# A change to a kernel

A Trainium2 kernel in raw Bass. Each change is traced through the code before it is run; then its result is given, and at the end why.

## The inputs

From the reference program:

~~~python
D_MODEL = 1024
BATCH = 1
SEQ = 512
DEPTH = 1
DN_HEADS = 8
DN_HEAD_DIM = 128
DN_WIDTH = DN_HEADS * DN_HEAD_DIM
CONV_K = 5
CHUNK = 64
MLA_HEADS = 8
Q_LORA = 512
KV_LORA = 256
NOPE_DIM = 128
ROPE_DIM = 64
V_DIM = 128
QK_DIM = NOPE_DIM + ROPE_DIM
MLA_WIDTH = MLA_HEADS * V_DIM
ROPE_THETA = 10000.0
Q_BLOCK = 128
N_EXPERTS = 16
CAPACITY_FACTOR = 2
D_EXPERT = 1024
N_BRANCHES = 2
N_MOD = 6
EPS = 1e-6
IN_SPLITS = (3 * DN_WIDTH,
             DN_WIDTH,
             2 * DN_HEADS,
             2 * DN_HEADS,
             Q_LORA,
             KV_LORA,
             ROPE_DIM,
             N_BRANCHES * D_MODEL)
N_IN = sum(IN_SPLITS)
DEPTH_2 = 2
MIX_WIDTH = D_MODEL
CONV_A_WIDTH = MIX_WIDTH // 4
DIFF_WIDTH = MIX_WIDTH // 2
CONF_WIDTH = MIX_WIDTH - CONV_A_WIDTH - DIFF_WIDTH
N_DIFF_HEADS = 4
DIFF_HEAD_DIM = DIFF_WIDTH // (2 * N_DIFF_HEADS)
DIFF_V_DIM = 2 * DIFF_HEAD_DIM
SHORT_CONV_K = 3
CONF_CONV_K = 31
RMS_EPS = 1e-6
LN_EPS = 1e-5
def setup_inputs(seed=0):
    out = dict(first_inputs(seed))
    for name, value in second_inputs(seed + 1).items():
        if name != "x":
            out[name + "_2"] = value
    return out
def setup_inputs(seed=0):
    import zlib
    import numpy as np
    out = dict(_drawn_inputs(seed))
    spreads = {}
    factors = {'g_mix': 3.314,
     'dn_o_gain': 3.682,
     'q_gain': 8.0,
     'kv_gain': 4.433,
     'g_ffn': 3.352,
     'glu_b_2': 6.726,
     'conf_dw_b_2': 3.529,
     'conf_ln_g_2': 6.58,
     'conf_ln_b_2': 7.772,
     'lam_k1_2': 4.737,
     'lam_k2_2': 8.0,
     'diff_subln_g_2': 4.528,
     'ffn_norm_g_2': 3.172,
     'final_norm_g_2': 2.824}
    for name, (base, spread) in spreads.items():
        noise = np.random.default_rng([zlib.crc32(name.encode()), seed]).standard_normal(out[name].shape)
        drawn = base * np.exp(spread * noise) if base else spread * noise
        out[name] = __import__('jax').numpy.asarray(drawn.astype(out[name].dtype))
    for name, factor in factors.items():
        out[name] = (out[name] * factor).astype(out[name].dtype)
    return out
~~~

## The kernel

This version passes the check below. Parts that the changes do not touch are left out, as marked.

~~~python
from contextlib import ExitStack
import numpy as np
import concourse.bass as bass
from concourse import mybir
F32 = mybir.dt.float32
I32 = mybir.dt.int32
F32R = mybir.dt.float32r
ALU = mybir.AluOpType
ACT = mybir.ActivationFunctionType
AX_X = mybir.AxisListType.X
P = 128
SEQ, DM = 512, 1024
TT = SEQ // P
KD = DM // P
EPS, LN_EPS = 1e-6, 1e-5
HEADS, HD = 8, 128
CONV_K = 5
NOPE, ROPE, VD = 128, 64, 128
QK = NOPE + ROPE
# ... lines 20 to 22 left out
LAYERS = 2
FB = 2816 // P
CONF_K = 31
# ... lines 26 to 30 left out
RING = 8
RAW = 4
# ... lines 33 to 37 left out
PER_PAIR, PER_LAYER = 24, 48
N_LAYER = N_EXPERT + PAIRS * PER_PAIR
M_IN, M_OUT, M_UP = 0, 11, 15
M_DOWN = M_UP + FB
C_B, C_CQ, C_CKV, C_KR, C_GATES = 4096, 4128, 4640, 4896, 4960
R_C, R_BMOD, R_GMIX, R_GFFN, R_QG, R_KVG, R_OG, R_A = 0, 8, 56, 64, 72, 76, 78, 79
L_MIX, L_FFN, L_GLU, L_DWB, L_LNG, L_LNB, L_SC, L_SUB, L_DW, L_ROWS = 0, 8, 16, 20, 22, 24, 26, 32, 33, 95
def build(nc, A, out):
    ctx = ExitStack()
    sems = {}
    def sem(name):
        if name not in sems:
            sems[name] = ctx.enter_context(nc.semaphore(name))
        return sems[name]
    with ctx:
        base = nc.sbuf_base + (-nc.sbuf_base) % 64
        top = nc.sbuf_usable_end
        def at(name, offset, shape, dt=F32):
            return nc.alloc_sbuf_tensor_at(name, shape, dt, offset=base + offset)
        class Region:
            def __init__(self, start, end):
                self.pos, self.end = start, end
            def __call__(self, name, shape, dt=F32):
                t = at(name, self.pos, shape, dt)
                self.pos += 4 * int(np.prod(shape[1:]))
                self.pos += (-self.pos) % 32
                assert self.pos <= self.end, (name, self.pos, self.end)
                return t
        everything = Region(0, (top - base) // 64 * 64)
        ring = [everything(f"ring{i}", [P, 2048]) for i in range(RING)]
        x = everything("x", [P, TT, DM])
        HT_AT = everything.pos
        hT = everything("hT", [P, KD, SEQ])
        XN_AT = everything.pos
        xn = everything("xn", [P, TT, DM])
        XN_END = everything.pos
        ident = everything("ident", [P, P])
        cols_a = everything("cols_a", [P, R_A])
        cols_l = everything("cols_l", [P, L_ROWS])
# ... lines 77 to 79 left out
        mod_g2 = everything("mod_g2", [P, KD])
        silu_c = everything("silu_c", [P, KD])
        silu_cb = everything("silu_cb", [P, KD, 32])
        quarter_col = everything("quarter_col", [P, 1])
        GT2_AT = everything.pos
# ... lines 85 to 91 stand in the diff
        eps_col = everything("eps_col", [P, 2])
        ss = everything("ss", [P, 16])
        rms = everything("rms", [P, 16])
        rstd = everything("rstd", [P, 16])
        ARENA, ARENA_END = everything.pos, everything.end
        bank = [ctx.enter_context(nc.psum_tensor(f"bank{i}", [P, 512], F32)) for i in range(8)]
# ... lines 98 to 104 left out
        HEADW_AT = r.pos
# ... lines 106 to 144 left out
        sr = Region(HEADW_AT + 16384, ARENA_END)
# ... lines 146 to 184 left out
        part = r("part", [P, 2, 2, SEQ])
# ... lines 186 to 216 left out
        lam_s = r("lam_s", [P, 4])
        lam_i = r("lam_i", [P, 2])
        lam_c = r("lam_c", [P, LAYERS, 2])
        lam_p = r("lam_p", [P, 2, 64])
        causal = r("causal", [P, P])
        ones = r("ones", [P, P])
        upd3 = r("upd3", [P, 2])
        ln_rs = r("ln_rs", [P, SEQ])
        conv_acc = r("conv_acc", [P, 2, SEQ])
# ... lines 226 to 228 left out
        yT_hi = at("yT_hi", XN_AT, [P, KD, SEQ], F32R)
        ffn_hi = at("ffn_hi", XN_AT, [P, 2, 2, SEQ], F32R)
        ffn_lo = at("ffn_lo", XN_AT + 8192, [P, 2, 2, SEQ], F32R)
        raw = [ring[(N_LAYER + i) % RING] for i in range(RAW)]
        w_hi, w_lo = [], []
# ... lines 234 to 237 left out
        r = Region(ARENA, ARENA + 4 * FB * SEQ)
        glu = r("glu", [P, 2, 30 + SEQ])
        conf = r("conf", [P, 2, SEQ])
        prod = r("prod", [P, 2, 2 + SEQ])
        q2T = r("q2T", [P, 4, SEQ])
# ... lines 243 to 260 stand in the diff
        hi_ready, lo_ready, parts_used = sem("hi_ready"), sem("lo_ready"), sem("parts_used")
        ONCE = {
            "vector_steps": (
# ... lines 264 to 266 left out
            "tensor_steps": (
                "rows_turned", "mod1_sums", "mod1_done", "small_done", "gc_done", "latent_done", "gate1_done",
                "gate2_done", "kr_done", "mod2_turned", "router_done", "aff_turned", "slot_turned"
# ... lines 270 to 276 stand in the diff
            ),
        }
        step = {name: sem(engine) for engine, names in ONCE.items() for name in names}
        step_count = {name: i + 1 for names in ONCE.values() for i, name in enumerate(names)}
        def reached(eng, name):
            eng.wait_ge(step[name], step_count[name])
        EACH_TURN = {
# ... lines 284 to 299 left out
                "gate_done", "up_done", "down_done",
            ),
            "layer_tensor": (
# ... lines 303 to 312 stand in the diff
        turn_place = {name: (len(names), i + 1) for names in EACH_TURN.values() for i, name in enumerate(names)}
        def in_turn(eng, name, turn):
            per_turn, place = turn_place[name]
            eng.wait_ge(once_a_turn[name], turn * per_turn + place)
# ... lines 317 to 319 left out
        def parts_ready(eng, m, l):
            eng.wait_ge(lo_ready, l * PER_LAYER + RAW + m + 1)
        def parts_free(eng, m, l):
            eng.wait_ge(parts_used, l * PER_LAYER + m + 1)
        def split_k(w, m):
            return w[m % 2][:, :].rearrange("p (k n) -> p k n", k=KD)
# ... lines 326 to 331 left out
        def kcols(w, c0, n):
            return w[:, c0:c0 + n].rearrange("(k p) n -> p k n", p=P)
# ... lines 334 to 336 left out
        def _(sp):
# ... lines 338 to 397 left out
            with sp.Fori(0, PAIRS) as pair:
                n = N_EXPERT
                for w in (A["w_gate"][0], A["w_up"][0], A["w_down"][0]):
                    for j in range(4):
                        for a in range(2):
                            src = w[bass.ds(pair * 2 + a, 1), j * 256:(j + 1) * 256, :].rearrange("e (k p) n -> p (e k) n", p=P)
                            load(n, wide(n), src, pair, PER_PAIR)
                            n += 1
            def load_raw(m, src, l, chunks=1):
                if chunks:
# ... lines 408 to 430 stand in the diff
            for t in range(TT):
                sp.wait_ge(sem("y_ready"), t + 1)
                sp.dma_start(out[0, t * P:(t + 1) * P, :], x[:, t, :]).then_inc(sem("stored"), 16)
            sp.wait_ge(sem("stored"), 16 * TT)
        @block.gpsimd
        def _(pool):
# ... lines 437 to 447 left out
            for i in range(7):
                s = 1 << i
                blk = level_blk[:, i, :].rearrange("p (b s) -> p b s", s=s)
# ... lines 451 to 517 left out
            pool.wait_ge(chunk_used, N_LAYER - RING + RAW)
            pool.sem_inc(lo_ready, RAW)
            pool.wait_ge(sem("x_ready"), 2)
            pool.memset(causal[:], 0.0)
            pool.memset(ones[:], 1.0)
            pool.drain()
# ... lines 524 to 533 stand in the diff
                return act.activation(dst, src, ACT.Copy)
            def flat(ap):
                return ap.rearrange("(r p) -> r p", p=P)
            def row_rms(scratch, t):
                act.activation(scratch[:, t, :], x[:, t, :], ACT.Square, accum_out=ss[:, t:t + 1])
                act.drain()
                act.activation(rms[:, t:t + 1], ss[:, t:t + 1], ACT.Sqrt, scale=1.0 / DM, bias=eps_col[:, 0:1]).then_inc(sem("rms_ready"), 1)
# ... lines 541 to 730 left out
            def gathered(n):
                act.wait_ge(sem("gather_done"), n)
                for k in range(4, 8):
                    last = act.activation(xeT[:, k, :], bank[5][:, (k - 4) * P:(k - 3) * P], ACT.Identity,
                                          scale=mod_g2[:, k:k + 1], bias=mod_sh2[:, k:k + 1])
                last.then_inc(sem("xeT_act"), 1)
            gathered(1)
            with act.Fori(0, PAIRS) as pair:
                in_turn(act, "gate_done", pair)
                for hf in range(2):
                    act.activation(hid[:, hf * 512:(hf + 1) * 512], bank[hf][:], ACT.Silu).then_inc(sem("silu_hid"), 1)
# ... lines 742 to 745 left out
                copy(ye[:, bass.ds(pair, 1), 0:512].rearrange("p a n -> p (a n)"), bank[6][:]).then_inc(sem("ye_act"), 1)
            for t in range(TT):
# ... lines 748 to 753 stand in the diff
                copy(w_hi[m % 2][:], raw[m % RAW][:]).then_inc(hi_ready, 1)
            def turned_hi(n, gain):
                for k in range(KD):
                    act.wait_ge(sem("turned"), (n + 2) * KD + k + 1)
                    act.activation(hT_hi[:, k, :], bank[4 + k % 4][:], ACT.Copy, scale=gain(k)).then_inc(sem("hT_hi_ready"), 1)
            def split_hid(j):
                act.wait_ge(sem("ffn_hid"), l * FB + 2 * j + 2)
                parts_free(act, M_DOWN + j, l)
                copy(ffn_hi[:, j % 2], ffn_hT[:, 2 * j:2 * j + 2, :]).then_inc(sem("ffn_hi_ready"), 1)
            with act.Fori(0, LAYERS) as l:
# ... lines 764 to 777 left out
                for j, name in enumerate(("lam_q1_2", "lam_k1_2", "lam_q2_2", "lam_k2_2")):
                    act.dma_start(lam_in[:, j, :], A[name][bass.ds(l, 1)].to_broadcast([P, 64])).then_inc(sem("rows_l_in"), 16)
                norm_sums(l * 2 + 3)
                in_turn(act, "cols_l_ready", l)
                turned_hi(l * 2, lambda k: cols_l[:, L_MIX + k:L_MIX + k + 1])
# ... lines 783 to 812 stand in the diff
                        j = (n % 2) * 2 + m
                        act.wait_ge(sem("nmax2_ready"), l * 32 + 2 * n + m + 1)
                        act.activation(p2[:, j, 0:w], bank[j][:, 0:w], ACT.Exp, bias=nmax2[:, j:j + 1],
                                       accum_out=psum2[:, j:j + 1]).then_inc(sem("exp2_done"), 1)
# ... lines 817 to 856 stand in the diff
                turned_hi(l * 2 + 1, lambda k: cols_l[:, L_FFN + k:L_FFN + k + 1])
                for j in range(FB // 2):
                    split(M_UP + 2 * j + 2)
                    for f in range(2 * j, 2 * j + 2):
                        act.wait_ge(sem("ffn_gate"), l * FB + f + 1)
# ... lines 862 to 872 left out
        def _(pe):
# ... lines 874 to 1255 left out
            def mm3(dst, a, b, start, stop, before=False):
                first = mm(dst, a[0], b[0], start=start, stop=False)
                if before:
                    first.then_inc(parts_used, 1)
                mm(dst, a[0], b[1], start=False, stop=False)
                return mm(dst, a[1], b[0], start=False, stop=stop)
            def both(ap, *idx):
                return [part[idx] for part in ap]
            h2T, y2T, hidT2 = (hT_hi, hT_lo), (yT_hi, yT_lo), (ffn_hi, ffn_lo)
            every = slice(None)
            def blocks2(dst, m, b, before=False):
                w = [split_k(part, m) for part in (w_hi, w_lo)]
                for k in range(KD):
                    last = mm3(dst, both(w, every, k, slice(b * P, (b + 1) * P)), both(h2T, every, k), k == 0, k == KD - 1,
                               before and k == 0)
                return last
            def tokens2(dst, t, src, m, before=False):
                w = [split_k(part, m) for part in (w_hi, w_lo)]
                for k in range(KD):
                    last = mm3(dst, both(src, every, k, slice(t * P, (t + 1) * P)), both(w, every, k), k == 0, k == KD - 1,
                               before and k == 0)
                return last
            pe.drain()
            pe.sem_inc(parts_used, 2)
            with pe.Fori(0, LAYERS) as l:
                m = M_IN
                pe.wait_ge(sem("x_ready"), l * 2 + 2)
                pe.wait_ge(sem("rows_l_in"), l * 208 + 208)
                pe.transpose(bank[0][:, 0:L_ROWS], rows_l[:], ident[0:L_ROWS, 0:L_ROWS]).then_inc(once_a_turn["rows_l_turned"], 1)
# ... lines 1285 to 1302 stand in the diff
                            pe.wait_ge(sem("rot_ready"), l * 8 + 4)
                            for t in range(TT):
                                last = pe.transpose(bank[4 + b][:, t * P:(t + 1) * P], rot[t // 2][:, t % 2, b * P:(b + 1) * P], ident[:])
                                if b == 0 and t == 0:
                                    last.then_inc(parts_used, 1)
                            last.then_inc(sem("qk2_turned"), 1)
                        pe.wait_ge(sem("qk2T_ready"), l * 8 + 4)
                    for c in range(2):
                        parts_ready(pe, m, l)
                        for t in range(TT):
                            last = tokens2(bank[b0 + t][:, c * 256:(c + 1) * 256], t, h2T, m,
                                           before=t == 0 and (c == 1 or j < 2))
                        m += 1
                    last.then_inc(once_a_turn[("q2_done", "k2_done", "v2_done")[j]], 1)
                pe.wait_ge(sem("rot_ready"), l * 8 + 8)
                for b in range(4):
                    for t in range(TT):
                        last = pe.transpose(bank[b][:, t * P:(t + 1) * P], rot[2 + t // 2][:, t % 2, b * P:(b + 1) * P], ident[:])
                        if b == 0 and t == 0:
# ... lines 1322 to 1328 stand in the diff
                        pe.wait_ge(sem("exp2_done"), l * 32 + 2 * (i - 2) + 2)
# ... lines 1330 to 1382 stand in the diff
                pe.wait_ge(sem("hT_lo_ready"), l * (2 * KD) + 2 * KD)
                for j in range(FB // 2):
                    for s in range(2):
                        parts_ready(pe, m, l)
# ... lines 1387 to 1407 left out
        def _(dve):
# ... lines 1409 to 1622 left out
            def rotate(lo, hi, c, s, src_lo, src_hi):
                shape = list(src_lo.shape)
                n = int(np.prod(shape[1:]))
                fit = {3: "p (a b) -> p a b", 4: "p (a b c) -> p a b c"}[len(shape)]
                sizes = dict(zip("abc", shape[1:]))
                t0 = rope_buf[:, 0, 0:n].rearrange(fit, **sizes)
                t1 = rope_buf[:, 1, 0:n].rearrange(fit, **sizes)
                tt(t0, src_lo, c, ALU.mult)
                tt(t1, src_hi, s, ALU.mult)
                dve.drain()
                tt(lo, t0, t1, ALU.subtract)
                dve.drain()
                tt(t0, src_hi, c, ALU.mult)
                tt(t1, src_lo, s, ALU.mult)
                dve.drain()
                tt(hi, t0, t1, ALU.add)
                dve.drain()
# ... lines 1640 to 1791 left out
            with dve.Fori(0, LAYERS) as l:
# ... lines 1793 to 1802 left out
                dve.tensor_reduce(lam_s[:, 0:2], lam_p[:], AX_X, ALU.add)
                dve.drain().then_inc(once_a_turn["lam_dots"], 1)
                norm_scale(l * 2 + 2, None, None)
# ... lines 1806 to 1902 stand in the diff
                        dve.wait_ge(sem("out2_done"), l * 16 + c * TT + t + 1)
                        cs = slice(c * 256, c * 256 + 256)
                        tt(x[:, t, cs], x[:, t, cs], bank[c % 2 * 4 + t][:, 0:256], ALU.add).then_inc(sem("out2_added"), 1)
# ... lines 1906 to 1951 left out
~~~

## The check

Each version is built for the chip and then run in the instruction-level simulator with its race detector on. The run must end, and the outputs must be finite and agree with the reference within bounds. A version can fail by a data race, a semaphore race, a deadlock, NaN or inf, wrong values, a read of memory that it has not written, or a refusal by the build. The simulator fills memory that was never written with NaN and refuses most reads of bytes that still belong to an earlier tile.

## Change 1, to the kernel above

~~~diff
--- before.py
+++ after.py
@@ -85,7 +85,9 @@
         gt2_b = everything("gt2_b", [P, DM])
         o_tok = at("o_tok", GT2_AT, [P, TT, P])
         q_sq = at("q_sq", GT2_AT + 2048, [P, SEQ])
+        ROUTER_AT = everything.pos
         w_router = everything("w_router", [P, KD, EXPERTS])
+        SMALL_AT = everything.pos
         small = everything("small", [P, TT, 96])
         cos = everything("cos", [P, 8, 32])
         sin = everything("sin", [P, 8, 32])
@@ -243,18 +245,22 @@
         k2T = r("k2T", [P, 4, SEQ])
         v2 = r("v2", [P, TT, 512])
         aT = r("aT", [P, 2, TT, P])
-        o2 = at("o2", HT_AT + 8192, [P, TT, 4, P])
+        o2_pairs = [at("o2_a", GT2_AT, [P, 2, TT, P]), at("o2_b", ARENA_END - 8192, [P, 2, TT, P])]
+        ident_r = at("ident_r", ROUTER_AT, [P, P], F32R)
+        sr = Region(SMALL_AT, SMALL_AT + 1536)
+        causal_r = sr("causal_r", [P, P], F32R)
+        pinv2 = sr("pinv2", [P, 16, 2])
+        mix2 = sr("mix2", [P, 2])
         rot = [at(f"rot{i}", XN_AT + 4096 * (i + 1) if i < 3 else ARENA + 4 * FB * SEQ, [P, 2, 512]) for i in range(4)]
         r = Region(AFTER_FFN, ARENA_END - 8192)
         PARTS_AT = r.pos
         hT_lo = r("hT_lo", [P, KD, SEQ], F32R)
         yT_lo = at("yT_lo", PARTS_AT, [P, KD, SEQ], F32R)
-        rope_2 = at("rope_2", ARENA + 4 * FB * SEQ + 4096, [P, 2, 256])
-        p2 = at("p2", HT_AT, [P, 4, SEQ])
+        rope_2 = at("rope_2", ARENA + 4 * FB * SEQ + 4096, [P, 2, SEQ])
+        p2 = at("p2", ARENA + 4 * FB * SEQ, [P, 4, SEQ])
         sig2 = at("sig2", ARENA + 4 * FB * SEQ + 4096, [P, 2, SEQ])
         nmax2 = r("nmax2", [P, 4])
         psum2 = r("psum2", [P, 4])
-        pinv2 = r("pinv2", [P, 4])
         landed = [sem(f"weights_landed_{i}") for i in range(RING)]
         chunk_used = sem("chunk_used")
         raw_landed = [sem(f"raw_landed_{i}") for i in range(RAW)]
@@ -270,7 +276,7 @@
             ),
             "scalar_steps": (
                 "silu_c_ready", "mod1_part_ready", "rope_ready", "small_ready", "sp_ready", "gc_exp", "latent_rms", "krT_ready",
-                "aff_exp",
+                "aff_exp", "mask_parts",
             ),
             "pool_steps": (
                 "ident_ready", "masks_ready", "route_consts", "block2_consts"
@@ -303,10 +309,10 @@
                 "rows_l_turned", "q2_done", "k2_done", "v2_done", "conf_mean", "conf_var", "ffn_done",
             ),
             "layer_scalar": (
-                "lam_exp", "v2_ready", "o2_rms", "ln_rms",
+                "lam_exp", "v2_ready", "o2_rms", "ln_rms", "o2_last_rms",
             ),
             "layer_vector": (
-                "cols_l_ready", "lam_dots", "o2_normed",
+                "cols_l_ready", "lam_dots", "o2_rstd", "o2_normed",
             ),
         }
         once_a_turn = {name: sem(group) for group, names in EACH_TURN.items() for name in names}
@@ -408,23 +414,23 @@
                     sp.wait_ge(lo_ready, l * PER_LAYER + m + chunks)
                 dst = raw[m % RAW][:, :].rearrange("p (k n) -> p k n", k=2 if m >= M_DOWN else KD)
                 sp.dma_start(dst, src).then_inc(raw_landed[m % RAW], 16)
-            with sp.Fori(0, LAYERS) as l:
+            for l in range(LAYERS):
                 m = M_IN
-                wi = A["w_in_2"][bass.ds(l, 1)].rearrange("l k n -> (l k) n")
-                for c0 in (2304, 2560, 256, 512, 0, 768, 1024, 1280, 1536, 1792, 2048):
-                    load_raw(m, kcols(wi, c0, 256), l, {512: 2, 0: 0}.get(c0, 1))
+                wi = A["w_in_2"][l]
+                for i, c0 in enumerate((2304, 2560, 768, 1024, 1280, 1536, 1792, 2048, 256, 512, 0)):
+                    load_raw(m, kcols(wi, c0, 256), l, {3: 2, 4: 0}.get(i, 1))
                     m += 1
-                wo = A["w_out_2"][bass.ds(l, 1)].rearrange("l k n -> (l k) n")
+                wo = A["w_out_2"][l]
                 for c in range(4):
                     load_raw(m, kcols(wo, c * 256, 256), l)
                     m += 1
-                wg = A["w_gate_2"][bass.ds(l, 1)].rearrange("l k n -> (l k) n")
-                wu = A["w_up_2"][bass.ds(l, 1)].rearrange("l k n -> (l k) n")
+                wg = A["w_gate_2"][l]
+                wu = A["w_up_2"][l]
                 for j in range(FB // 2):
                     for w in (wg, wu):
                         load_raw(m, kcols(w, j * 256, 256), l)
                         m += 1
-                wd = A["w_down_2"][bass.ds(l, 1)].rearrange("l k n -> (l k) n")
+                wd = A["w_down_2"][l]
                 for j in range(FB // 2):
                     load_raw(m, wd[j * 256:(j + 1) * 256, :].rearrange("(k p) n -> p k n", p=P), l)
                     m += 1
@@ -524,10 +530,16 @@
             pool.affine_select(out=causal[:], in_=causal[:], pattern=[[-1, P]], compare_op=ALU.is_ge, fill=-1e30,
                                base=0, channel_multiplier=1)
             pool.drain().then_inc(step["block2_consts"], 1)
-            with pool.Fori(0, LAYERS * PER_LAYER // RAW) as g:
-                for i in range(RAW):
-                    pool.wait_ge(hi_ready, g * RAW + i + 1)
-                    pool.tensor_tensor(w_lo[i % 2][:], raw[i][:], w_hi[i % 2][:].bitcast(F32), ALU.subtract).then_inc(lo_ready, 1)
+            with pool.Fori(0, LAYERS) as l:
+                for m in range(PER_LAYER):
+                    pool.wait_ge(hi_ready, l * PER_LAYER + m + 1)
+                    pool.tensor_tensor(w_lo[m % 2][:], raw[m % RAW][:], w_hi[m % 2][:].bitcast(F32), ALU.subtract).then_inc(lo_ready, 1)
+                    if m == M_OUT + 1:
+                        in_turn(pool, "o2_rstd", l)
+                        for hd in range(3):
+                            o = o2_pairs[hd // 2][:, hd % 2]
+                            r4 = rstd[:, hd * TT:(hd + 1) * TT].unsqueeze(2).to_broadcast([P, TT, P])
+                            pool.tensor_tensor(o, o, r4, ALU.mult).then_inc(sem("o2_scaled"), 1)
         @block.scalar
         def _(act):
             def copy(dst, src):
@@ -748,6 +760,9 @@
                 act.wait_ge(sem("x_tile"), TT + t + 1)
                 row_rms(xn, t)
             act.sem_inc(sem("rows_l_free"), 1)
+            reached(act, "block2_consts")
+            copy(ident_r[:], ident[:])
+            copy(causal_r[:], causal[:]).then_inc(step["mask_parts"], 1)
             def split(m):
                 act.wait_ge(raw_landed[m % RAW], l * (16 * PER_LAYER // RAW) + 16 * (m // RAW + 1))
                 parts_free(act, m, l)
@@ -783,30 +798,26 @@
                 in_turn(act, "lam_dots", l)
                 act.activation(lam_s[:, 0:2], lam_s[:, 0:2], ACT.Exp).then_inc(once_a_turn["lam_exp"], 1)
                 split(2)
-                split(3)
                 for b in range(2):
                     act.wait_ge(sem("proj_done"), l * 10 + 3 + b)
                     act.activation(sig2[:, b, :], bank[2 + b][:], ACT.Sigmoid, bias=cols_l[:, L_GLU + 2 + b:L_GLU + 3 + b])\
                         .then_inc(sem("glu_sig"), 1)
-                split(4)
-                for b in range(2):
-                    act.wait_ge(sem("proj_done"), l * 10 + 5 + b)
-                    copy(prod[:, b, 2:], bank[4 + b][:]).then_inc(sem("ac_ready"), 1)
-                for m in range(5, M_OUT):
+                for m in range(3, 7):
                     split(m)
-                for j in range(2):
-                    dst = q2T if j == 0 else k2T
-                    if j == 1:
-                        split(M_OUT)
-                        split(M_OUT + 1)
+                def evac_turned(j):
                     for b in range(4):
                         act.wait_ge(sem("qk2_turned"), l * 8 + j * 4 + b + 1)
-                        act.activation(dst[:, b, :], bank[(4 if j == 0 else 0) + b][:], ACT.Copy,
+                        act.activation((q2T, k2T)[j][:, b, :], bank[(4 if j == 0 else 0) + b][:], ACT.Copy,
                                        scale=0.125 if j == 0 else 1.0).then_inc(sem("qk2T_ready"), 1)
+                evac_turned(0)
+                split(7)
+                split(8)
+                evac_turned(1)
                 in_turn(act, "v2_done", l)
                 for t in range(TT):
                     last = copy(v2[:, t, :], bank[4 + t][:])
                 last.then_inc(once_a_turn["v2_ready"], 1)
+                split(9)
                 def exps(n):
                     w = (n % 4 + 1) * P
                     for m in range(2):
@@ -817,40 +828,53 @@
                 def evac_a(n):
                     w = n % 4 + 1
                     act.wait_ge(sem("a_turned"), l * 16 + n + 1)
-                    copy(aT[:, n % 2, 0:w, :], bank[4 + n % 2][:, 0:w * P].rearrange("p (k q) -> p k q", k=w))\
+                    copy(aT[:, n % 2, 0:w, :], bank[4][:, 0:w * P].rearrange("p (k q) -> p k q", k=w))\
                         .then_inc(sem("aT_ready"), 1)
                 def evac_o(n):
                     act.wait_ge(sem("pv2_done"), l * 16 + n + 1)
-                    act.activation(o2[:, n % 4, n // 4, :], bank[6 + n % 2][:, 0:P], ACT.Copy).then_inc(sem("o2_ready"), 1)
+                    src = bank[6][:, n % 4 * P:(n % 4 + 1) * P]
+                    act.activation(o2_pairs[n // 8][:, n // 4 % 2, n % 4, :], src, ACT.Copy, scale=pinv2[:, n, 0:1])
+                    act.activation(rot[n // 8][:, n % 8 // 4, n % 4 * P:(n % 4 + 1) * P], src, ACT.Square, scale=pinv2[:, n, 0:1],
+                                   accum_out=ss[:, n:n + 1]).then_inc(sem("o2_ready"), 1)
                 for n in range(16):
+                    if n in (2, 4):
+                        act.wait_ge(sem("proj_done"), l * 10 + 4 + n // 2)
+                        copy(prod[:, n // 2 - 1, 2:], bank[7][:]).then_inc(sem("ac_ready"), 1)
                     exps(n)
                     if n >= 1:
                         evac_a(n - 1)
                     if n >= 2:
                         evac_o(n - 2)
+                    if n in (5, 9, 13):
+                        split(8 + n // 4 + 1)
+                    if n == 11:
+                        for b in range(2):
+                            act.wait_ge(sem("conf_centred"), l * 2 + b + 1)
+                            act.activation(glu[:, b, 0:SEQ], conf[:, b, :], ACT.Square).then_inc(sem("conf_sq"), 1)
+                    if n == 13:
+                        for b in range(2):
+                            act.wait_ge(sem("ya_ready"), l * 2 + b + 1)
+                            copy(yT_hi[:, b, :], conv_acc[:, b, :]).then_inc(sem("yT_hi_ready"), 1)
+                act.drain()
+                act.activation(rms[:, 0:12], ss[:, 0:12], ACT.Sqrt, scale=1.0 / VD, bias=eps_col[:, 0:1]).then_inc(once_a_turn["o2_rms"], 1)
+                in_turn(act, "conf_var", l)
+                act.activation(ln_rs[:], bank[5][:], ACT.Sqrt, scale=1.0 / 256, bias=eps_col[:, 1:2]).then_inc(once_a_turn["ln_rms"], 1)
                 evac_a(15)
                 evac_o(14)
                 evac_o(15)
                 act.drain()
-                for n in range(16):
-                    act.activation(p2[:, n // 4, n % 4 * P:(n % 4 + 1) * P], o2[:, n % 4, n // 4, :], ACT.Square, accum_out=ss[:, n:n + 1])
-                act.drain()
-                act.activation(rms[:], ss[:], ACT.Sqrt, scale=1.0 / VD, bias=eps_col[:, 0:1]).then_inc(once_a_turn["o2_rms"], 1)
-                for b in range(2):
-                    act.wait_ge(sem("conf_centred"), l * 2 + b + 1)
-                    act.activation(conv_acc[:, b, :], conf[:, b, :], ACT.Square).then_inc(sem("conf_sq"), 1)
-                in_turn(act, "conf_var", l)
-                act.activation(ln_rs[:], bank[1][:], ACT.Sqrt, scale=1.0 / 256, bias=eps_col[:, 1:2]).then_inc(once_a_turn["ln_rms"], 1)
+                act.activation(rms[:, 12:16], ss[:, 12:16], ACT.Sqrt, scale=1.0 / VD, bias=eps_col[:, 0:1])\
+                    .then_inc(once_a_turn["o2_last_rms"], 1)
                 for b in range(4):
                     act.wait_ge(sem("o2_turned"), l * 4 + b + 1)
-                    act.activation(yT_hi[:, 2 + b, :], bank[4 + b][:], ACT.Copy, scale=lam_i[:, 1:2]).then_inc(sem("yT_hi_ready"), 1)
+                    act.activation(yT_hi[:, 2 + b, :], bank[(7, 5, 4, 6)[b]][:], ACT.Copy, scale=lam_i[:, 1:2]).then_inc(sem("yT_hi_ready"), 1)
                 for b in range(2):
                     act.wait_ge(sem("conf_normed"), l * 2 + b + 1)
-                    act.activation(conv_acc[:, b, :], conf[:, b, :], ACT.Silu, scale=cols_l[:, L_LNG + b:L_LNG + b + 1],
+                    act.activation(glu[:, b, 0:SEQ], conf[:, b, :], ACT.Silu, scale=cols_l[:, L_LNG + b:L_LNG + b + 1],
                                    bias=cols_l[:, L_LNB + b:L_LNB + b + 1])
                 act.drain()
                 for b in range(2):
-                    copy(yT_hi[:, 6 + b, :], conv_acc[:, b, :]).then_inc(sem("yT_hi_ready"), 1)
+                    copy(yT_hi[:, 6 + b, :], glu[:, b, 0:SEQ]).then_inc(sem("yT_hi_ready"), 1)
                 for m in range(M_OUT + 2, M_UP + 2):
                     split(m)
                 norm_sums(l * 2 + 4)
@@ -1285,18 +1309,13 @@
                 norm_turn(l * 2 + 2, l * 2)
                 pe.wait_ge(sem("hT_lo_ready"), l * (2 * KD) + KD)
                 in_turn(pe, "cols_l_ready", l)
-                for j, b0 in enumerate((0, 2, 4, 6, 0)):
+                for j in range(2):
                     parts_ready(pe, m, l)
-                    if j == 4:
-                        pe.wait_ge(sem("glu_ready"), l * 2 + 2)
                     for b in range(2):
-                        blocks2(bank[b0 + b][:], m, b, before=j > 0 and b == 0).then_inc(sem("proj_done"), 1)
+                        blocks2(bank[2 * j + b][:], m, b, before=j > 0 and b == 0).then_inc(sem("proj_done"), 1)
                     m += 1
                 for j, b0 in enumerate((4, 0, 4)):
-                    if j == 0:
-                        pe.wait_ge(sem("prod_ready"), l * 2 + 2)
                     if j == 1:
-                        pe.wait_ge(sem("ya_ready"), l * 2 + 2)
                         pe.wait_ge(sem("glu_ready"), l * 2 + 2)
                     if j == 2:
                         for b in range(4):
@@ -1322,7 +1341,6 @@
                             last.then_inc(parts_used, 1)
                     last.then_inc(sem("qk2_turned"), 1)
                 pe.wait_ge(sem("qk2T_ready"), l * 8 + 8)
-                in_turn(pe, "v2_ready", l)
                 def scores2(i):
                     hd, q = i // 4, i % 4
                     if i >= 2:
@@ -1330,53 +1348,103 @@
                     rs = slice(hd % 2 * 64, hd % 2 * 64 + 64)
                     for m in range(2):
                         b = m * 2 + hd // 2
-                        mm(bank[i % 2 * 2 + m][:, 0:(q + 1) * P], q2T[rs, b, q * P:(q + 1) * P], k2T[rs, b, 0:(q + 1) * P],
-                           start=True, stop=True).then_inc(sem("sc2_done"), 1)
+                        sc = bank[i % 2 * 2 + m]
+                        mm(sc[:, 0:(q + 1) * P], q2T[rs, b, q * P:(q + 1) * P], k2T[rs, b, 0:(q + 1) * P],
+                           start=True, stop=False, skip_group_check=True)
+                        mm(sc[:, q * P:(q + 1) * P], ident_r[:], causal_r[:], start=False, stop=True, skip_group_check=True)\
+                            .then_inc(sem("sc2_done"), 1)
+                def fill2(n):
+                    blk, k = n // KD, n % KD
+                    mf, b = 8 + blk // 2, blk % 2
+                    if k == 0:
+                        if b == 0:
+                            parts_ready(pe, mf, l)
+                        if blk:
+                            pe.wait_ge(sem(("ac_ready", "prod_ready", "ya_ready")[(blk - 1) // 2]), l * 2 + (blk - 1) % 2 + 1)
+                    w = [split_k(part, mf) for part in (w_hi, w_lo)]
+                    last = mm3(bank[7][:], both(w, every, k, slice(b * P, (b + 1) * P)), both(h2T, every, k), k == 0, k == KD - 1,
+                               before=k + b == 0 and blk > 0)
+                    if k == KD - 1:
+                        last.then_inc(sem("proj_done"), 1)
                 def turn2(i):
                     pe.wait_ge(sem("a_ready"), l * 16 + i + 1)
-                    if i >= 2:
-                        pe.wait_ge(sem("aT_ready"), l * 16 + i - 1)
+                    if i >= 1:
+                        pe.wait_ge(sem("aT_ready"), l * 16 + i)
                     for k in range(i % 4 + 1):
-                        last = pe.transpose(bank[4 + i % 2][:, k * P:(k + 1) * P], p2[:, i % 2 * 2, k * P:(k + 1) * P], ident[:])
+                        last = pe.transpose(bank[4][:, k * P:(k + 1) * P], p2[:, i % 2 * 2, k * P:(k + 1) * P], ident[:])
+                        if i == 11 and k == 0:
+                            last.then_inc(parts_used, 1)
                     last.then_inc(sem("a_turned"), 1)
                 def values2(i):
                     hd, q = i // 4, i % 4
                     pe.wait_ge(sem("aT_ready"), l * 16 + i + 1)
-                    if i >= 2:
-                        pe.wait_ge(sem("o2_ready"), l * 16 + i - 1)
+                    if i >= 4:
+                        pe.wait_ge(sem("o2_ready"), l * 16 + i - 3)
                     for k in range(q + 1):
-                        last = mm(bank[6 + i % 2][:, 0:P], aT[:, i % 2, k, :], v2[:, k, hd * VD:(hd + 1) * VD], start=k == 0, stop=k == q)
+                        last = mm(bank[6][:, i % 4 * P:(i % 4 + 1) * P], aT[:, i % 2, k, :], v2[:, k, hd * VD:(hd + 1) * VD],
+                                  start=k == 0, stop=k == q)
                     last.then_inc(sem("pv2_done"), 1)
+                reached(pe, "mask_parts")
                 scores2(0)
                 scores2(1)
+                in_turn(pe, "v2_ready", l)
                 for i in range(16):
                     if i + 2 < 16:
                         scores2(i + 2)
+                    if i < 12:
+                        for n in range(4 * i, 4 * i + 4):
+                            fill2(n)
+                    if i == 9:
+                        pe.wait_ge(sem("conf_ready"), l + 1)
+                        for b in range(2):
+                            last = mm(bank[5][:], ones[:], conf[:, b, :], start=b == 0, stop=b == 1)
+                        last.then_inc(once_a_turn["conf_mean"], 1)
+                    if i == 12:
+                        pe.wait_ge(sem("conf_sq"), l * 2 + 2)
+                        for b in range(2):
+                            last = mm(bank[5][:], ones[:], glu[:, b, 0:SEQ], start=b == 0, stop=b == 1)
+                        last.then_inc(once_a_turn["conf_var"], 1)
                     turn2(i)
                     if i >= 1:
                         values2(i - 1)
                 values2(15)
-                pe.wait_ge(sem("conf_ready"), l * 2 + 2)
-                pe.wait_ge(sem("exp2_done"), l * 32 + 32)
-                for b in range(2):
-                    last = mm(bank[0][:], ones[:], conf[:, b, :], start=b == 0, stop=b == 1)
-                last.then_inc(once_a_turn["conf_mean"], 1)
-                pe.wait_ge(sem("conf_sq"), l * 2 + 2)
-                for b in range(2):
-                    last = mm(bank[1][:], ones[:], conv_acc[:, b, :], start=b == 0, stop=b == 1)
-                last.then_inc(once_a_turn["conf_var"], 1)
-                in_turn(pe, "o2_normed", l)
                 for b in range(4):
+                    if b == 0:
+                        pe.wait_ge(sem("ya_ready"), l * 2 + 2)
+                    if b == 1:
+                        in_turn(pe, "ln_rms", l)
+                    if b == 3:
+                        in_turn(pe, "o2_normed", l)
+                    else:
+                        pe.wait_ge(sem("o2_scaled"), l * 3 + b + 1)
                     for t in range(TT):
-                        last = pe.transpose(bank[4 + b][:, t * P:(t + 1) * P], o2[:, t, b, :], ident[:])
+                        last = pe.transpose(bank[(7, 5, 4, 6)[b]][:, t * P:(t + 1) * P], o2_pairs[b // 2][:, b % 2, t, :], ident[:])
                     last.then_inc(sem("o2_turned"), 1)
-                pe.wait_ge(sem("yT_lo_ready"), l * KD + KD)
+                    if b == 2:
+                        parts_ready(pe, m + 3, l)
+                        pe.wait_ge(sem("exp2_done"), l * 32 + 32)
+                        for t in range(TT):
+                            for k in range(5):
+                                if t == 0 and k in (0, 2, 3, 4):
+                                    pe.wait_ge(sem("yT_lo_ready"), l * KD + max(2, k + 1))
+                                w = [split_k(part, m + 3) for part in (w_hi, w_lo)]
+                                mm3(bank[t][:, 0:256], both(y2T, every, k, slice(t * P, (t + 1) * P)), both(w, every, k), k == 0, False)
+                m += 3
                 for c in range(4):
                     parts_ready(pe, m, l)
                     for t in range(TT):
                         if c >= 2:
                             pe.wait_ge(sem("out2_added"), l * 16 + (c - 2) * TT + t + 1)
-                        tokens2(bank[c % 2 * 4 + t][:, 0:256], t, y2T, m, before=c > 0 and t == 0).then_inc(sem("out2_done"), 1)
+                        if c:
+                            last = tokens2(bank[c % 2 * 4 + t][:, 0:256], t, y2T, m, before=t == 0)
+                        else:
+                            w = [split_k(part, m) for part in (w_hi, w_lo)]
+                            for k in range(5, KD):
+                                if t == 0:
+                                    pe.wait_ge(sem("yT_lo_ready"), l * KD + k + 1)
+                                last = mm3(bank[t][:, 0:256], both(y2T, every, k, slice(t * P, (t + 1) * P)), both(w, every, k),
+                                           False, k == KD - 1)
+                        last.then_inc(sem("out2_done"), 1)
                     m += 1
                 pe.drain().then_inc(parts_used, 1)
                 norm_turn(l * 2 + 3, l * 2 + 1)
@@ -1806,97 +1874,108 @@
                 turned_lo(l * 2, lambda k: cols_l[:, L_MIX + k:L_MIX + k + 1])
                 in_turn(dve, "lam_exp", l)
                 copy(lam_s[:, 2:4].unsqueeze(1), lam_c[:, bass.ds(l, 1), :])
-                tt(lam_i[:, 0:1], lam_s[:, 0:1], lam_s[:, 1:2], ALU.subtract)
-                dve.drain()
-                tt(lam_i[:, 0:1], lam_i[:, 0:1], lam_s[:, 2:3], ALU.add)
+                tt(lam_i[:, 0:1], lam_s[:, 1:2], lam_s[:, 0:1], ALU.subtract)
+                dve.drain()
+                tt(lam_i[:, 0:1], lam_i[:, 0:1], lam_s[:, 2:3], ALU.subtract)
                 tt(lam_i[:, 1:2], cols_l[:, L_SUB:L_SUB + 1], lam_s[:, 3:4], ALU.mult)
                 dve.drain()
                 for b in range(2):
                     dve.wait_ge(sem("glu_sig"), l * 2 + b + 1)
                     stt(glu[:, b, 30:], bank[b][:], cols_l[:, L_GLU + b:L_GLU + b + 1], sig2[:, b, :], ALU.add, ALU.mult)\
                         .then_inc(sem("glu_ready"), 1)
-                for b in range(2):
-                    dve.wait_ge(sem("ac_ready"), l * 2 + b + 1)
-                    dve.wait_ge(sem("proj_done"), l * 10 + 7 + b)
-                    tt(prod[:, b, 2:], prod[:, b, 2:], bank[6 + b][:], ALU.mult).then_inc(sem("prod_ready"), 1)
-                dve.drain()
-                for b in range(2):
-                    w = lambda j: cols_l[:, L_SC + 2 * j + b:L_SC + 2 * j + b + 1]
-                    ya = conv_acc[:, b, :]
-                    ts(ya, prod[:, b, 0:SEQ], w(0), None, ALU.mult)
-                    for j in (1, 2):
-                        dve.drain()
-                        stt(ya, prod[:, b, j:j + SEQ], w(j), ya, ALU.mult, ALU.add)
-                    dve.drain()
-                    dve.wait_ge(sem("proj_done"), l * 10 + 9 + b)
-                    tt(ya, ya, bank[b][:], ALU.mult).then_inc(sem("ya_ready"), 1)
-                    dve.drain()
-                    copy(yT_hi[:, b, :], ya)
                 def long_conv(first, last_tap):
                     for j in range(first, last_tap):
+                        dve.drain()
                         for b in range(2):
                             w = cols_l[:, L_DW + 2 * j + b:L_DW + 2 * j + b + 1]
                             if j == 0:
                                 ts(conf[:, b, :], glu[:, b, 0:SEQ], w, cols_l[:, L_DWB + b:L_DWB + b + 1], ALU.mult, ALU.add)
                             else:
                                 stt(conf[:, b, :], glu[:, b, j:j + SEQ], w, conf[:, b, :], ALU.mult, ALU.add)
-                        dve.drain()
-                long_conv(0, 14)
-                c3 = lambda tb: tb.unsqueeze(1).to_broadcast([P, 8, 32])
+                long_conv(0, 9)
+                c16 = lambda tb: tb.unsqueeze(1).to_broadcast([P, 16, 32])
                 for j in range(2):
                     in_turn(dve, "k2_done" if j else "q2_done", l)
                     for t in range(TT):
-                        src = bank[(0 if j else 4) + t][:].rearrange("p (g n) -> p g n", g=8)
-                        dst = rot[2 * j + t // 2][:, t % 2, :].rearrange("p (g n) -> p g n", g=8)
-                        rotate(dst[:, :, 0:32], dst[:, :, 32:64], c3(cos[:, TT + t, :]), c3(sin[:, TT + t, :]), src[:, :, 0:32], src[:, :, 32:64])
+                        src = bank[(0 if j else 4) + t][:].rearrange("p (g n) -> p g n", g=16)
+                        dst = rot[2 * j + t // 2][:, t % 2, :].rearrange("p (g a n) -> p g a n", g=8, a=2)
+                        halves = [rope_2[:, i, :].rearrange("p (g a n) -> p g a n", g=8, a=2) for i in range(2)]
+                        tt(rope_2[:, 0, :].rearrange("p (g n) -> p g n", g=16), src, c16(cos[:, TT + t, :]), ALU.mult)
+                        tt(rope_2[:, 1, :].rearrange("p (g n) -> p g n", g=16), src, c16(sin[:, TT + t, :]), ALU.mult)
+                        dve.drain()
+                        tt(dst[:, :, 0], halves[0][:, :, 0], halves[1][:, :, 1], ALU.subtract)
+                        tt(dst[:, :, 1], halves[0][:, :, 1], halves[1][:, :, 0], ALU.add)
                         dve.drain().then_inc(sem("rot_ready"), 1)
-                    long_conv(*((14, 25) if j == 0 else (25, CONF_K)))
+                    long_conv(*((9, 13) if j == 0 else (13, 19)))
                 def row_max2(n):
                     w = (n % 4 + 1) * P
                     for m in range(2):
                         j = n % 2 * 2 + m
                         dve.wait_ge(sem("sc2_done"), l * 32 + 2 * n + m + 1)
-                        tt(bank[j][:, w - P:w], bank[j][:, w - P:w], causal[:], ALU.add)
-                        dve.drain()
                         dve.tensor_reduce(nmax2[:, j:j + 1], bank[j][:, 0:w], AX_X, ALU.max, negate=True).then_inc(sem("nmax2_ready"), 1)
                 def combine(n):
                     w, j = (n % 4 + 1) * P, n % 2 * 2
                     dve.wait_ge(sem("exp2_done"), l * 32 + 2 * n + 2)
-                    dve.reciprocal(pinv2[:, j:j + 2], psum2[:, j:j + 2])
+                    dve.reciprocal(pinv2[:, n, :], psum2[:, j:j + 2])
                     dve.drain()
-                    ts(p2[:, j + 1, 0:w], p2[:, j + 1, 0:w], pinv2[:, j + 1:j + 2], lam_i[:, 0:1], ALU.mult, ALU.mult)
+                    stt(mix2[:, n % 2:n % 2 + 1], psum2[:, j:j + 1], lam_i[:, 0:1], pinv2[:, n, 1:2], ALU.mult, ALU.mult)
                     dve.drain()
-                    stt(p2[:, j, 0:w], p2[:, j, 0:w], pinv2[:, j:j + 1], p2[:, j + 1, 0:w], ALU.mult, ALU.subtract).then_inc(sem("a_ready"), 1)
-                in_turn(dve, "v2_done", l)
-                for b in range(2):
-                    tt(yT_lo[:, b, :], conv_acc[:, b, :], yT_hi[:, b, :].bitcast(F32), ALU.subtract).then_inc(sem("yT_lo_ready"), 1)
+                    stt(p2[:, j, 0:w], p2[:, j + 1, 0:w], mix2[:, n % 2:n % 2 + 1], p2[:, j, 0:w], ALU.mult, ALU.add).then_inc(sem("a_ready"), 1)
                 row_max2(0)
                 for n in range(16):
+                    if n in (6, 8):
+                        b = n // 2 - 3
+                        dve.wait_ge(sem("ac_ready"), l * 2 + b + 1)
+                        dve.wait_ge(sem("proj_done"), l * 10 + 7 + b)
+                        tt(prod[:, b, 2:], prod[:, b, 2:], bank[7][:], ALU.mult).then_inc(sem("prod_ready"), 1)
+                    if n in (10, 12):
+                        b = n // 2 - 5
+                        dve.wait_ge(sem("proj_done"), l * 10 + 9 + b)
+                        tt(conv_acc[:, b, :], conv_acc[:, b, :], bank[7][:], ALU.mult).then_inc(sem("ya_ready"), 1)
                     if n + 1 < 16:
                         row_max2(n + 1)
                     combine(n)
-                for b in range(2):
-                    dve.drain().then_inc(sem("conf_ready"), 1)
+                    if n < 8:
+                        long_conv(19 + n // 2 * 3 + n % 2 * 2, 19 + n // 2 * 3 + n % 2 + 2)
+                    if n == 8:
+                        dve.drain().then_inc(sem("conf_ready"), 1)
+                    if n in (7, 9):
+                        b = (n - 7) // 2
+                        w = lambda j: cols_l[:, L_SC + 2 * j + b:L_SC + 2 * j + b + 1]
+                        ya = conv_acc[:, b, :]
+                        dve.drain()
+                        ts(ya, prod[:, b, 0:SEQ], w(0), None, ALU.mult)
+                        for j in (1, 2):
+                            dve.drain()
+                            stt(ya, prod[:, b, j:j + SEQ], w(j), ya, ALU.mult, ALU.add)
+                    if n == 10:
+                        in_turn(dve, "conf_mean", l)
+                        for b in range(2):
+                            stt(conf[:, b, :], bank[5][:], -1.0 / 256, conf[:, b, :], ALU.mult, ALU.add).then_inc(sem("conf_centred"), 1)
+                    if n == 14:
+                        for b in range(2):
+                            dve.wait_ge(sem("yT_hi_ready"), l * KD + b + 1)
+                            tt(yT_lo[:, b, :], conv_acc[:, b, :], yT_hi[:, b, :].bitcast(F32), ALU.subtract).then_inc(sem("yT_lo_ready"), 1)
                 in_turn(dve, "o2_rms", l)
-                dve.reciprocal(rstd[:], rms[:])
-                dve.drain()
-                for n in range(16):
-                    ts(o2[:, n % 4, n // 4, :], o2[:, n % 4, n // 4, :], rstd[:, n:n + 1], None, ALU.mult)
-                dve.drain().then_inc(once_a_turn["o2_normed"], 1)
-                in_turn(dve, "conf_mean", l)
-                for b in range(2):
-                    stt(conf[:, b, :], bank[0][:], -1.0 / 256, conf[:, b, :], ALU.mult, ALU.add).then_inc(sem("conf_centred"), 1)
+                dve.reciprocal(rstd[:, 0:12], rms[:, 0:12])
+                dve.drain().then_inc(once_a_turn["o2_rstd"], 1)
                 in_turn(dve, "ln_rms", l)
                 dve.reciprocal(ln_rs[:], ln_rs[:])
-                dve.drain()
+                in_turn(dve, "o2_last_rms", l)
+                dve.reciprocal(rstd[:, 12:16], rms[:, 12:16])
+                dve.drain()
+                for t in range(TT):
+                    o = o2_pairs[1][:, 1, t, :]
+                    ts(o, o, rstd[:, 12 + t:13 + t], None, ALU.mult)
+                dve.drain().then_inc(once_a_turn["o2_normed"], 1)
                 for b in range(2):
                     tt(conf[:, b, :], conf[:, b, :], ln_rs[:], ALU.mult).then_inc(sem("conf_normed"), 1)
                 for b in range(6):
-                    dve.wait_ge(sem("yT_hi_ready"), l * 6 + b + 1)
+                    dve.wait_ge(sem("yT_hi_ready"), l * KD + b + 3)
                     if b < 4:
-                        last = stt(yT_lo[:, 2 + b, :], bank[4 + b][:], lam_i[:, 1:2], yT_hi[:, 2 + b, :].bitcast(F32), ALU.mult, ALU.subtract)
+                        last = stt(yT_lo[:, 2 + b, :], bank[(7, 5, 4, 6)[b]][:], lam_i[:, 1:2], yT_hi[:, 2 + b, :].bitcast(F32), ALU.mult, ALU.subtract)
                     else:
-                        last = tt(yT_lo[:, 2 + b, :], conv_acc[:, b - 4, :], yT_hi[:, 2 + b, :].bitcast(F32), ALU.subtract)
+                        last = tt(yT_lo[:, 2 + b, :], glu[:, b - 4, 0:SEQ], yT_hi[:, 2 + b, :].bitcast(F32), ALU.subtract)
                     last.then_inc(sem("yT_lo_ready"), 1)
                 for c in range(4):
                     for t in range(TT):
~~~

### Trace

1. Hunks, in order.
 - Allocations: `o2_pairs` at `GT2_AT` and `ARENA_END - 8192`; `ident_r` over `w_router`; `causal_r`, `pinv2`, `mix2` over `small`; `p2` moves from `HT_AT` to `ARENA + 4*FB*SEQ`; `rope_2` doubles.
 - Steps: `mask_parts`, `o2_last_rms`, `o2_rstd` added.
 - SP: loop unrolled, column order changed.
 - Pool: 48 chunks per layer, with scaling of three heads at m=12.
 - ACT: splits spread through attention; `evac_o` scales and squares; Square and Silu go into `glu`.
 - PE: mask by matmul; `fill2` on bank 7; bank 4 for transposes; bank 6 in four slices for values; output projection begun early.
 - DVE: new rotation, split long conv, folded combine, interleaved short conv.

2. Space and aliases. `gt2_b` is 4096 B and `o2_a` is 2·4·128·4 = 4096 B. `small` is 4·96·4 = 1536 B, holding 512+128+32. `p2` (8192 B) covers `rot[3]`, then `rope_2`/`sig2`. `exps(0)` writes `p2` after `evac_turned(1)` has waited for all eight `qk2_turned`, so the transposes of `rot[3]` are finished. Other users of the last 8192 B of the arena are in omitted lines.

3. Does `glu[:, b, 0:SEQ]` ruin the 30 zero columns for layer 1? The region has exactly the size 4·FB·SEQ that the FFN hidden activations would need, and a pad there would need clearing each layer. The memset, if any, is in the omitted lines before line 1802, so this cannot be settled from print. Within a layer the last conv tap is at n=7, and ACT writes `glu` after `conf_centred` at n=10.

4. Chunk order. m=0,1 are 2304, 2560; m=2..7 are q, k, v; m=8..10 are 256, 512, 0. The PE uses them in that order. `parts_used`: chunk 0 is freed at m=1; 1 to 4 through q and k; 5 by the q transposes; 6 by v's second half; 7 by the k transposes; 8 and 9 at blocks 2 and 4; 10 by `if i == 11 and k == 0`; 11 to 13 at c=1..3; 14 by the drain. The count agrees with `l * PER_LAYER + m + 1`.

5. Deadlock by splits. ACT does `split(8 + n // 4 + 1)`: n=5 gives 10, n=9 gives 11, n=13 gives 12. Split 10 needs chunk 8 freed, at PE i=4 before `turn2(4)`, which `evac_a(4)` has already seen. Split 12 needs `turn2(11)`, likewise past. Pool stops after m=12 for `o2_rstd`; that needs ACT's `o2_rms`, which follows the loop and needs no chunk 13. No cycle there.

6. Bank 7. Blocks 0..5 finish at i=1,3,5,7,9,11 and give `proj_done` 5..10. ACT copies at n=2 and 4; DVE multiplies at n=6, 8 and 10, 12. Block 1 waits for `ac_ready` 1, block 2 for 2, block 3 for `prod_ready` 1, block 4 for 2, block 5 for `ya_ready` 1, and the first output transpose for `ya_ready` 2. Each reuse follows its evacuation. Block 0 follows `in_turn(pe, "v2_ready", l)`.

7. Is `hT_lo` overwritten early by its alias `yT_lo`? The removed DVE wait on `v2_done` guarded this. The new write at n=14 follows DVE's own wait for `proj_done` 10 at n=12, the last reader.

8. Conv. Taps 0–8, 9–12, 13–18, then n=0: 19,20; n=1: 21; n=6: 28,29; n=7: 30. All 31 are covered. Each tap opens with a drain. `conf_ready` is now one per layer and PE waits for `l + 1`. Mean at i=9, centring at DVE n=10, squares at ACT n=11, variance at i=12: `conf_sq` needs nothing later than `combine(10)`. Bank 5's variance write follows both centring reads through `conf_sq`.

9. Scores. The first matmul sets the bits over (q+1)·128 columns and the second, without start, adds `causal` on the last 128: identity transposed times mask gives rows by query. The Trainium skill's PSUM page says a write without `first_mm` accumulates where the bit is set, so this adds. `ident_r` and `causal_r` are written as F32R and `mask_parts` is waited for.

10. Combine. `lam_i` is now −λ. mix = s0·(−λ)/s1, and the scale 1/s0 in `evac_o` gives p0/s0 − λ·p1/s1. Drains separate reciprocal, mix and use. `exps(n)` rewrites `p2` only after `evac_a(n-2)` saw its transposes finish.

11. Rotation. Products with cos and sin over 16 groups of 32; lo·c − hi·s and hi·c + lo·s follow a drain. Correct.

12. Values. `values2(i)` writes slice i%4 of bank 6 after `o2_ready` i−3, so slice i−4 has been read. Groups do not interleave, so clearing the bank's bits harms none. Could ACT read slice (n−2)%4 while PE writes slice (n−1)%4? `evac_a(n-1)` releases `values2(n-1)` and `evac_o(n-2)` follows at once; no wait separates them. Bytes differ, yet the skill's PSUM page says disjoint columns of one bank × quadrant still collide on the chip. The earlier banks 6 and 7 alternated. Whether the race detector counts by bytes or by bank, no printed line shows. This stays open.

13. Tail. `rms[:, 0:12]` follows `evac_o(13)` and a drain. Pool scales heads 0–2, DVE head 3; PE waits `o2_scaled` and `o2_normed`. `yT_hi_ready` totals 2+4+2 = 8 = KD. Early projection at k=4 waits for `yT_lo_ready` 5, reached without the transposes of head 3; k=5 follows head 3. Bank 5 waits for `ln_rms`, bank 4 for `aT_ready` 16, bank 6 for `evac_o(15)` through `o2_last_rms`. Banks 4–7 at c=1 follow `yT_lo_ready` 8.

14. Turn counters. ACT issues `o2_rms`, `ln_rms`, `o2_last_rms` in listed order; DVE `o2_rstd`, then `o2_normed`. One engine increments each.

15. Weighing. Every byte-level reuse traced closes with a wait. The sole candidate is the unordered same-bank access on bank 6, possible as a bank conflict. The riskiest new reuse by bytes is the slice itself, closed by `pe.wait_ge(sem("o2_ready"), l * 16 + i - 3)`. The forecast is a pass, with the bank conflict the leading alternative.

Verdict before the run: it passes the check (chance of passing: 62 in 100).

### Result

The version failed with a data race.

~~~text
PsumBankConflict: PSUM bank conflict (core 0): PE WRITE(bank6) and the earlier Activation READ(bank6) both use PSUM bank 6, partitions 0-31, and nothing orders them: the earlier instruction is Activation instruction #691 and engine PE is only synchronized with Activation instructions through #689.
Prior Instruction I-1936 : ACT Activation out=[dt.float32@rot0_218_set:[[1024, 128], [1, 128]], dt.float32@ss_78_set:[[16, 128], [1, 1]]] in=[dt.float32@bank6_set:[[512, 128], [1, 128]], 0, dt.float32@pinv2_216_set:[[32, 128], [1, 1]], 0] func=ActivationFunctionType.Square  update:S[o2_ready]++1
Current Instruction I-5403 :  PE Matmult wait:S[aT_ready]>=R[PE_tmp_5365] out=[dt.float32@bank6_set+128:[[512, 128], [1, 128]]] in=[dt.float32@v2_210_set:[[2048, 128], [1, 128]], dt.float32@aT_211_set+512:[[1024, 128], [1, 128]]] start_tensor_calc=True stop_tensor_calc=False tile_size=(128, 128) tile_position=(0, 0) 
~~~

## Trying a fix

Step 12 found this: Activation #691 is the Square of `evac_o(0)` on bank6, PE's write at bank6+128 is `values2(1)`, and synchronization stops at #689. No spare bank exists during attention, so `values2(i)` has to wait for `o2_ready` number i, which ends `evac_o(i-1)`.

~~~diff
--- before.py
+++ after.py
@@ -1379,6 +1379,6 @@
                     hd, q = i // 4, i % 4
                     pe.wait_ge(sem("aT_ready"), l * 16 + i + 1)
-                    if i >= 4:
-                        pe.wait_ge(sem("o2_ready"), l * 16 + i - 3)
+                    if i >= 1:
+                        pe.wait_ge(sem("o2_ready"), l * 16 + i)
                     for k in range(q + 1):
                         last = mm(bank[6][:, i % 4 * P:(i % 4 + 1) * P], aT[:, i % 2, k, :], v2[:, k, hd * VD:(hd + 1) * VD],
~~~

Each write to bank 6 now follows the whole preceding evacuation, and that evacuation waits only for `pv2_done` number i, already given by `values2(i-1)`. ACT runs `evac_o(i-1)` straight after `evac_a(i)`, for which PE waits anyway, so no cycle arises. Banks 4, 5 and 7 already have such waits. The remaining risk is a fault in later code or an alias in left-out lines that this stop hid. Chance of passing: 82 in 100.

The patched version passed the check.

The run confirms that the wait closes the reported conflict without a deadlock in the simulator; the patched version was not run on a chip. The patch cures the fault and keeps the four slices, but gives up overlap of a value matmul with its neighbour's evacuation. "No spare bank exists during attention" is false: bank 5 is idle from the read of `v2` to `if i == 9:`. Alternating would need another place for the convolution sums after that.

## Why change 1 failed

The rule comes from the Trainium skill's page on PSUM and from the message: two engines conflict by bank and 32-partition quadrant, though the columns differ. The original kernel alternated banks 6 and 7, and `if i >= 2` ordered the reuse of each. The page measured TensorE writes against ScalarE reads, so if the two overlapped on a chip, the run would end with a collision error, and the read would mostly return wrong data.

The trace in hindsight. Step 12 reached the exact pair, found no wait, cited the bank × quadrant rule, then left it open: "Whether the race detector counts by bytes or by bank, no printed line shows." No line printed before the run settles how the detector counts, so that sentence was true; but the page's rule and the missing wait already made the pair a fault on the chip. The removed lines `if i >= 2:` and `bank[6 + n % 2]` showed the lost protection.

Step 15 then called a same-bank access with no ordering wait "possible" and ranked a pass above it. It also named `o2_ready` at `i - 3` as the line that closes the riskiest reuse by bytes, which is true, but that line orders only the tiles up to i−4, never the neighbour i−1.

To carry over. When outputs that alternated between PSUM banks are packed into column slices of one bank, check that each matmul write is ordered, before or after, against every access by another engine to any slice of that bank in the same quadrant: ordering is owed per bank and quadrant, not per slice.
